# Reworked issue order in a four-piece hybrid-mixer kernel: queued weight-remainder stores, earlier loads of parked projections, more yield points in the side strands, and changed ordering around the first look-ahead norm

A Trainium2 kernel in Tile, reviewed for correctness before it was run.

## The reference

~~~python
import math
import jax, jax.numpy as jnp
from jax import lax
import numpy as np
D_MODEL = 1024
BATCH = 1
SEQ = 2048
DEPTH = 1
DEC_BATCH = 8
DEC_SEQ = 1
PAST_LEN = 16384
PAGE_SIZE = 128
MIX = D_MODEL
GROUP_W = MIX // 4
GM_HEADS = 4
GM_HEAD_DIM = GROUP_W // GM_HEADS
GM_CHUNK = 128
SSM_CH = 16
SSM_GROUPS = GROUP_W // SSM_CH
SSM_P = 64
CONV_W = 3
WKV_N = 64
WKV_HEADS = GROUP_W // WKV_N
LORA_W = 32
LORA_A = 32
LORA_G = 64
D_TM = 3 * GROUP_W + LORA_W + LORA_A + LORA_G
IN_COLS = 6 * GROUP_W + D_TM
IN_SPLITS = [GROUP_W * i for i in range(1, 7)]
TM_SPLITS = [GROUP_W, 2 * GROUP_W, 3 * GROUP_W, 3 * GROUP_W + LORA_W, 3 * GROUP_W + LORA_W + LORA_A]
D_FF = -(-(8 * D_MODEL) // (3 * 256)) * 256
NORM_EPS = 1e-6
GM_LN_EPS = 1e-5
WKV_LN_EPS = 64e-5
kernel_name = 'hybrid_gmlp_s5_conv_rwkv7_step'
def rmsnorm(x, g):
    xf = x.astype(jnp.float32)
    y = xf * lax.rsqrt(jnp.mean(xf * xf, axis=-1, keepdims=True) + NORM_EPS) * g.astype(jnp.float32)
    return y.astype(x.dtype)
def chunk_gmlp(zu, zv, ln_g, ln_b, ws, bs):
    bsz, t, _ = zu.shape
    u = jax.nn.gelu(zu)
    vf = jax.nn.gelu(zv.astype(jnp.float32))
    mu = jnp.mean(vf, axis=-1, keepdims=True)
    var = jnp.mean(jnp.square(vf - mu), axis=-1, keepdims=True)
    vn = ((vf - mu) * lax.rsqrt(var + GM_LN_EPS) * ln_g.astype(jnp.float32)
          + ln_b.astype(jnp.float32)).astype(zu.dtype)
    tc = min(t, GM_CHUNK)
    nc = t // tc
    wm = ws[:, :tc, :tc] * jnp.tril(jnp.ones((tc, tc), ws.dtype))
    vc = vn.reshape(bsz, nc, tc, GM_HEADS, GM_HEAD_DIM)
    s = jnp.einsum('hts,bcshd->bcthd', wm, vc) + jnp.transpose(bs[:, :tc])[None, None, :, :, None]
    return u * s.reshape(bsz, t, GROUP_W).astype(zu.dtype), vn
def s5_ssm(zu, s_re0, s_im0, a_re, a_im, log_dt, b_re, b_im, c_re, c_im, d, glu_w, glu_b):
    f32 = jnp.float32
    bsz, t, _ = zu.shape
    u = zu.astype(f32).reshape(bsz, t, SSM_GROUPS, SSM_CH)
    lam_re = jnp.minimum(a_re.astype(f32), -1e-4)
    lam_im = a_im.astype(f32)
    dt = jnp.exp(log_dt.astype(f32))
    mag = jnp.exp(lam_re * dt)
    lb_re = mag * jnp.cos(lam_im * dt)
    lb_im = mag * jnp.sin(lam_im * dt)
    den = lam_re * lam_re + lam_im * lam_im
    f_re = ((lb_re - 1.0) * lam_re + lb_im * lam_im) / den
    f_im = (lb_im * lam_re - (lb_re - 1.0) * lam_im) / den
    br, bi = b_re.astype(f32), b_im.astype(f32)
    bb_re = f_re[..., None] * br - f_im[..., None] * bi
    bb_im = f_re[..., None] * bi + f_im[..., None] * br
    bu_re = jnp.einsum('btgh,gph->tbgp', u, bb_re)
    bu_im = jnp.einsum('btgh,gph->tbgp', u, bb_im)
    a_r = jnp.broadcast_to(lb_re, (t, 1, SSM_GROUPS, SSM_P))
    a_i = jnp.broadcast_to(lb_im, (t, 1, SSM_GROUPS, SSM_P))
    def combine(e1, e2):
        a1r, a1i, b1r, b1i = e1
        a2r, a2i, b2r, b2i = e2
        return (a2r * a1r - a2i * a1i, a2r * a1i + a2i * a1r,
                a2r * b1r - a2i * b1i + b2r, a2r * b1i + a2i * b1r + b2i)
    pa_r, pa_i, sr, si = lax.associative_scan(combine, (a_r, a_i, bu_re, bu_im), axis=0)
    s0r = s_re0.astype(f32)[None]
    s0i = s_im0.astype(f32)[None]
    st_re = pa_r * s0r - pa_i * s0i + sr
    st_im = pa_r * s0i + pa_i * s0r + si
    y = (jnp.einsum('tbgp,ghp->btgh', st_re, c_re.astype(f32))
         - jnp.einsum('tbgp,ghp->btgh', st_im, c_im.astype(f32))
         + d.astype(f32) * u)
    y = jax.nn.gelu(y.reshape(bsz, t, GROUP_W))
    out = y * jax.nn.sigmoid(y @ glu_w.astype(f32) + glu_b.astype(f32))
    return out.astype(zu.dtype), st_re[-1], st_im[-1]
def short_conv(zx, zb, zc, buf, conv_w, conv_b):
    t = zx.shape[1]
    z = zc * zx
    zp = jnp.concatenate([buf.astype(z.dtype), z], axis=1)
    y = conv_b + sum(conv_w[j] * zp[:, j:j + t] for j in range(CONV_W))
    return zb * y, zp[:, t:]
def rwkv7(zd, prev, s0, mu, w0, w2, a0, a2, g2, k_k, k_a, r_k, ln_g, ln_b):
    f32 = jnp.float32
    bsz, t, _ = zd.shape
    zprev = jnp.concatenate([prev[:, None, :].astype(zd.dtype), zd[:, :-1]], axis=1)
    zs = zd + mu * (zprev - zd)
    r, k, v, xw, xa, xg = jnp.split(zs, TM_SPLITS, axis=-1)
    w = -jax.nn.softplus(-(w0 + jnp.tanh(xw) @ w2).astype(f32)) - 0.5
    decay = jnp.exp(-jnp.exp(w))
    a = jax.nn.sigmoid((a0 + xa @ a2).astype(f32))
    g = (jax.nn.sigmoid(xg) @ g2).astype(f32)
    hs = (bsz, t, WKV_HEADS, WKV_N)
    rf = r.astype(f32).reshape(hs)
    kf = k.astype(f32).reshape(hs)
    vf = v.astype(f32).reshape(hs)
    ah = a.reshape(hs)
    dh = decay.reshape(hs)
    kk = kf * k_k.astype(f32).reshape(WKV_HEADS, WKV_N)
    kk = kk / jnp.maximum(jnp.linalg.norm(kk, axis=-1, keepdims=True), 1e-12)
    kf = kf * (1.0 + (ah - 1.0) * k_a.astype(f32).reshape(WKV_HEADS, WKV_N))
    a_vec = -kk
    b_vec = kk * ah
    def step(S, inp):
        r_t, d_t, k_t, v_t, a_t, b_t = inp
        sa = jnp.einsum('bhvk,bhk->bhv', S, a_t)
        S = (S * d_t[:, :, None, :] + sa[..., None] * b_t[:, :, None, :]
             + v_t[..., None] * k_t[:, :, None, :])
        return S, jnp.einsum('bhvk,bhk->bhv', S, r_t)
    xs = tuple(jnp.moveaxis(q, 1, 0) for q in (rf, dh, kf, vf, a_vec, b_vec))
    S, o = lax.scan(step, s0.astype(f32), xs)
    o = jnp.moveaxis(o, 0, 1)
    m = jnp.mean(o, axis=-1, keepdims=True)
    var = jnp.mean(jnp.square(o - m), axis=-1, keepdims=True)
    on = ((o - m) * lax.rsqrt(var + WKV_LN_EPS) * ln_g.astype(f32).reshape(WKV_HEADS, WKV_N)
          + ln_b.astype(f32).reshape(WKV_HEADS, WKV_N))
    bonus = jnp.sum(rf * kf * r_k.astype(f32), axis=-1, keepdims=True) * vf
    out = (on + bonus).reshape(bsz, t, GROUP_W) * g
    return out.astype(zd.dtype), zd[:, -1], S
def setup_inputs(seed: int = 0) -> dict:
    key = jax.random.key(seed)
    ks = iter(jax.random.split(key, 64))
    f32 = jnp.float32
    def nrm(shape, scale):
        return jax.random.normal(next(ks), shape, f32) * scale
    def gain(shape):
        return 1.0 + nrm(shape, 0.02)
    def unif(shape, lo, hi):
        return jax.random.uniform(next(ks), shape, f32, lo, hi)
    L, G, P, H, N = DEPTH, SSM_GROUPS, SSM_P, WKV_HEADS, WKV_N
    return {
        'x_prompt': nrm((BATCH, SEQ, D_MODEL), 1.0),
        'x_sample': nrm((DEC_BATCH, DEC_SEQ, D_MODEL), 1.0),
        'state_wkv': nrm((L, DEC_BATCH, H, N, N), 0.3),
        'state_shift': nrm((L, DEC_BATCH, D_TM), 1.0),
        'state_ssm_re': nrm((L, DEC_BATCH, G, P), 0.3),
        'state_ssm_im': nrm((L, DEC_BATCH, G, P), 0.3),
        'state_conv': nrm((L, DEC_BATCH, CONV_W - 1, GROUP_W), 1.0),
        'norm1_g': gain((L, D_MODEL)),
        'w_in': nrm((L, D_MODEL, IN_COLS), D_MODEL ** -0.5),
        'gm_ln_g': gain((L, GROUP_W)),
        'gm_ln_b': nrm((L, GROUP_W), 0.02),
        'gm_ws': nrm((L, GM_HEADS, GM_CHUNK, GM_CHUNK), GM_CHUNK ** -0.5),
        'gm_bs': gain((L, GM_HEADS, GM_CHUNK)),
        'ssm_a_re': -0.5 + nrm((L, G, P), 0.01),
        'ssm_a_im': math.pi * jnp.arange(P, dtype=f32) + nrm((L, G, P), 0.01),
        'ssm_log_dt': unif((L, G, P), math.log(1e-3), math.log(1e-1)),
        'ssm_b_re': nrm((L, G, P, SSM_CH), (2 * SSM_CH) ** -0.5),
        'ssm_b_im': nrm((L, G, P, SSM_CH), (2 * SSM_CH) ** -0.5),
        'ssm_c_re': nrm((L, G, SSM_CH, P), P ** -0.5),
        'ssm_c_im': nrm((L, G, SSM_CH, P), P ** -0.5),
        'ssm_d': nrm((L, G, SSM_CH), 1.0),
        'ssm_glu_w': nrm((L, GROUP_W, GROUP_W), GROUP_W ** -0.5),
        'ssm_glu_b': nrm((L, GROUP_W), 0.02),
        'conv_w': nrm((L, CONV_W, GROUP_W), CONV_W ** -0.5),
        'conv_b': nrm((L, GROUP_W), 0.02),
        'tm_mu': unif((L, D_TM), 0.0, 1.0),
        'tm_w0': unif((L, GROUP_W), -6.0, -1.0),
        'tm_w2': nrm((L, LORA_W, GROUP_W), 0.1 * LORA_W ** -0.5),
        'tm_a0': nrm((L, GROUP_W), 0.1),
        'tm_a2': nrm((L, LORA_A, GROUP_W), 0.1 * LORA_A ** -0.5),
        'tm_g2': nrm((L, LORA_G, GROUP_W), LORA_G ** -0.5),
        'tm_k_k': 0.85 + nrm((L, GROUP_W), 0.02),
        'tm_k_a': gain((L, GROUP_W)),
        'tm_r_k': nrm((L, H, N), 0.1),
        'tm_ln_g': gain((L, GROUP_W)),
        'tm_ln_b': nrm((L, GROUP_W), 0.02),
        'w_out': nrm((L, MIX, D_MODEL), 0.5 * MIX ** -0.5),
        'norm2_g': gain((L, D_MODEL)),
        'ffn_w_gu': nrm((L, D_MODEL, 2 * D_FF), D_MODEL ** -0.5),
        'ffn_w_down': nrm((L, D_FF, D_MODEL), 0.5 * D_FF ** -0.5),
        'norm_f_g': gain((D_MODEL,)),
    }
def reference(x_prompt, x_sample, state_wkv, state_shift, state_ssm_re, state_ssm_im, state_conv,
              norm1_g, w_in, gm_ln_g, gm_ln_b, gm_ws, gm_bs,
              ssm_a_re, ssm_a_im, ssm_log_dt, ssm_b_re, ssm_b_im, ssm_c_re, ssm_c_im, ssm_d,
              ssm_glu_w, ssm_glu_b, conv_w, conv_b,
              tm_mu, tm_w0, tm_w2, tm_a0, tm_a2, tm_g2, tm_k_k, tm_k_a, tm_r_k, tm_ln_g, tm_ln_b,
              w_out, norm2_g, ffn_w_gu, ffn_w_down, norm_f_g):
    def run_layer(x, l, wkv0, shift0, sre0, sim0, conv0):
        h = rmsnorm(x, norm1_g[l])
        z = h @ w_in[l]
        zau, zav, zbu, zcx, zcb, zcc, zd = jnp.split(z, IN_SPLITS, axis=-1)
        ya, v_rows = chunk_gmlp(zau, zav, gm_ln_g[l], gm_ln_b[l], gm_ws[l], gm_bs[l])
        yb, s_re, s_im = s5_ssm(zbu, sre0, sim0, ssm_a_re[l], ssm_a_im[l], ssm_log_dt[l],
                                ssm_b_re[l], ssm_b_im[l], ssm_c_re[l], ssm_c_im[l], ssm_d[l],
                                ssm_glu_w[l], ssm_glu_b[l])
        yc, conv_new = short_conv(zcx, zcb, zcc, conv0, conv_w[l], conv_b[l])
        yd, shift_new, wkv_new = rwkv7(zd, shift0, wkv0, tm_mu[l], tm_w0[l], tm_w2[l], tm_a0[l],
                                       tm_a2[l], tm_g2[l], tm_k_k[l], tm_k_a[l], tm_r_k[l],
                                       tm_ln_g[l], tm_ln_b[l])
        x = x + jnp.concatenate([ya, yb, yc, yd], axis=-1) @ w_out[l]
        gate, up = jnp.split(rmsnorm(x, norm2_g[l]) @ ffn_w_gu[l], 2, axis=-1)
        x = x + (jax.nn.silu(gate) * up) @ ffn_w_down[l]
        return x, wkv_new, shift_new, s_re, s_im, conv_new, v_rows
    bp = x_prompt.shape[0]
    dtp = x_prompt.dtype
    xp, xs = x_prompt, x_sample
    wkv_p, wkv_s, sh_p, sh_s, re_p, re_s, im_p, im_s, cv_p, cv_s, chv_s = ([] for _ in range(11))
    for l in range(DEPTH):
        xp, a1, a2, a3, a4, a5, _ = run_layer(
            xp, l,
            jnp.zeros((bp, WKV_HEADS, WKV_N, WKV_N), dtp),
            jnp.zeros((bp, D_TM), dtp),
            jnp.zeros((bp, SSM_GROUPS, SSM_P), dtp),
            jnp.zeros((bp, SSM_GROUPS, SSM_P), dtp),
            jnp.zeros((bp, CONV_W - 1, GROUP_W), dtp))
        wkv_p.append(a1); sh_p.append(a2); re_p.append(a3); im_p.append(a4); cv_p.append(a5)
        xs, b1, b2, b3, b4, b5, b6 = run_layer(
            xs, l, state_wkv[l], state_shift[l], state_ssm_re[l], state_ssm_im[l], state_conv[l])
        wkv_s.append(b1); sh_s.append(b2); re_s.append(b3); im_s.append(b4); cv_s.append(b5)
        chv_s.append(b6)
    y_prompt = rmsnorm(xp, norm_f_g)
    y_sample = rmsnorm(xs, norm_f_g)
    return (y_prompt, y_sample,
            jnp.stack(wkv_p), jnp.stack(wkv_s),
            jnp.stack(sh_p), jnp.stack(sh_s),
            jnp.stack(re_p), jnp.stack(re_s),
            jnp.stack(im_p), jnp.stack(im_s),
            jnp.stack(cv_p), jnp.stack(cv_s),
            jnp.stack(chv_s))
_first_inputs = setup_inputs
def setup_inputs(seed=0):
    import zlib
    import numpy as np
    out = dict(_first_inputs(seed))
    spreads = {}
    factors = {'gm_ln_g': 7.774,
     'gm_ln_b': 7.625,
     'gm_bs': 8.0,
     'ssm_a_re': 16.876,
     'ssm_glu_b': 64.0,
     'conv_b': 8.0,
     'tm_w2': 8.0,
     'tm_ln_g': 33.96,
     'tm_ln_b': 35.165,
     'norm2_g': 6.909,
     'ssm_c_re': 3.092,
     'ssm_c_im': 3.281,
     'ssm_glu_w': 2.988,
     'tm_r_k': 2.876}
    for name, (base, spread) in spreads.items():
        noise = np.random.default_rng([zlib.crc32(name.encode()), seed]).standard_normal(out[name].shape)
        drawn = base * np.exp(spread * noise) if base else spread * noise
        out[name] = __import__('jax').numpy.asarray(drawn.astype(out[name].dtype))
    for name, factor in factors.items():
        out[name] = (out[name] * factor).astype(out[name].dtype)
    return out
_narrow_inputs = setup_inputs
def setup_inputs(seed=0):
    out = dict(_narrow_inputs(seed))
    wider = {'gm_ln_g': 3.14,
     'gm_ln_b': 3.14,
     'gm_bs': 4.69,
     'ssm_a_re': 4.54,
     'ssm_glu_b': 5.12,
     'conv_b': 4.72}
    for name, times in wider.items():
        mean = out[name].mean()
        out[name] = (mean + times * (out[name] - mean)).astype(out[name].dtype)
    return out
_drawn_inputs = setup_inputs
def setup_inputs(seed=0):
    import zlib
    import numpy as np
    out = dict(_drawn_inputs(seed))
    spreads = {}
    factors = {'ssm_glu_w': 2.883}
    for name, (base, spread) in spreads.items():
        noise = np.random.default_rng([zlib.crc32(name.encode()), seed]).standard_normal(out[name].shape)
        drawn = base * np.exp(spread * noise) if base else spread * noise
        out[name] = __import__('jax').numpy.asarray(drawn.astype(out[name].dtype))
    for name, factor in factors.items():
        out[name] = (out[name] * factor).astype(out[name].dtype)
    return out
~~~

## The kernel before

This version passed the check below.

Parts that the change does not touch are left out, as marked.

~~~python
import math
from contextlib import ExitStack
import concourse.bass as bass
import concourse.tile as tile
from concourse import mybir
from concourse._compat import with_exitstack
F32 = mybir.dt.float32
F32R = mybir.dt.float32r
BF16 = mybir.dt.bfloat16
I32 = mybir.dt.int32
AF = mybir.ActivationFunctionType
ALU = mybir.AluOpType
PSUM = bass.MemoryType.PSUM
DRAM = bass.MemoryType.DRAM
P = 128
KT = 8
FT = 22
NS = 8
TP = 512
TW = TP + NS
CH = 32
EPS = 1e-6
LN_EPS = 1e-5
WKV_EPS = 64e-5
EM = math.exp(-0.5)
PV = {}
# ... lines 27 to 32 left out
NPV = _o
def bview(t):
    return t.bitcast(BF16).rearrange("p (n two) -> p n two", two=2)[:, :, 1]
class Split:
    def __init__(self, hi, lo, n):
        self.hi, self.lo = hi, lo
        self.bf = bview(hi)
# ... lines 40 to 49 left out
def trunk(ctx: ExitStack, tc: tile.TileContext, I, O):
    nc = tc.nc
    V, S, G, T = nc.vector, nc.scalar, nc.gpsimd, nc.tensor
    npiece = I["xq"].shape[0]
    last = npiece - 1
    const = ctx.enter_context(tc.tile_pool(name="const", bufs=1))
    ring = ctx.enter_context(tc.tile_pool(name="ring", bufs=1))
    wpool = ctx.enter_context(tc.tile_pool(name="wpool", bufs=2))
    gz = ctx.enter_context(tc.tile_pool(name="gz", bufs=6))
    npool = ctx.enter_context(tc.tile_pool(name="npool", bufs=1))
    gen = ctx.enter_context(tc.tile_pool(name="gen", bufs=9))
    rw = ctx.enter_context(tc.tile_pool(name="rw", bufs=1))
    sm = ctx.enter_context(tc.tile_pool(name="sm", bufs=16))
    st_p = ctx.enter_context(tc.tile_pool(name="st", bufs=3))
    mm = ctx.enter_context(tc.tile_pool(name="mm", bufs=4, space=PSUM))
    mx = ctx.enter_context(tc.tile_pool(name="mx", bufs=3, space=PSUM))
    ms = ctx.enter_context(tc.tile_pool(name="ms", bufs=1, space=PSUM))
    dr = ctx.enter_context(tc.tile_pool(name="dr", bufs=1, space=DRAM))
# ... lines 68 to 73 left out
    anchors = {}
    class hp:
        def __init__(self, o):
            self.o = o
# ... lines 78 to 84 left out
    class Strand:
        def __init__(self, gen, prio, wait=0.0, norm=False):
            self.gen, self.prio, self.wake, self.over = gen, prio, now[0] + wait, False
            self.norm, self.loose = norm, False
            strands.append(self)
        def step(self):
            with ExitStack() as es:
                es.enter_context(hp(self.prio))
                for a in () if self.loose else anchors.values():
                    es.enter_context(tc.issue_after(a.ins))
                d = next(self.gen, None)
            if d is None:
# ... lines 97 to 106 left out
    def finish(*ts):
        while any(not t.over for t in ts):
            for t in [t for t in strands if t in ts or t.norm]:
                if not t.over:
                    t.step()
    def wait_for(*cond):
        while not all(c() for c in cond):
            yield 4
    def nm(s):
        uid[0] += 1
        return f"{s}_{uid[0]}"
    def gt():
        return gen.tile([P, 528], F32, tag="g", name=nm("g"))
    def zt_(n="z"):
        return gz.tile([P, 528], F32, tag="t", name=nm(n))
    def st16():
        return sm.tile([P, 16], F32, tag="s", name=nm("s"))
    def mmt():
        return mm.tile([P, 512], F32, tag="m", name=nm("m"))
    def mxt():
        return mx.tile([P, 512], F32, tag="x", name=nm("x"))
    def mst():
        return ms.tile([P, 512], F32, tag="ms", name=nm("ms"))
    def cload(name, shape, src=None):
        t = const.tile(shape, F32, name="c_" + name)
        nc.sync.dma_start(t, I[name] if src is None else src)
        return t
    def blocks(q):
# ... lines 135 to 137 left out
    SM = 1
# ... lines 139 to 146 left out
    with hp(60000):
        pv = const.tile([P, NPV], F32, name="c_pv")
# ... lines 149 to 158 left out
    with hp(60000):
        pre = sm.tile([P, 16], F32, tag="s", name="pre")
        V.memset(pre[:, :1], 1.0)
        act(pre[:, 1:2], pre[:, 0:1], AF.Sqrt)
    half = const.tile([P, 3, 2], F32, name="half")
    V.tensor_scalar(half[:, 0], cols("w0"), 0.5, None, op0=ALU.mult)
    V.tensor_scalar(half[:, 1], cols("a0"), 0.5, None, op0=ALU.mult)
    V.tensor_scalar(half[:, 2], cols("gb"), 0.5, None, op0=ALU.mult)
    kb = const.tile([P, 5], F32, name="kb")
    for i, v in enumerate((EPS, LN_EPS, WKV_EPS, -0.25 * EM, 1.0)):
        V.memset(kb[:, i : i + 1], v)
    lod = dr.tile([186, P, 512], BF16, name="lod")
    rests = {}
    cast = [None]
    def weights(keys, when=None):
        parts = [[] for _ in keys]
        for i, (key, pl) in [(i, x) for i in range(2) for x in zip(keys, parts)]:
            src = I[key[0]]
            for n in key[1:]:
                src = src[n]
            seen = (key, i) in rests
            if not seen:
                rests[key, i] = len(rests)
            kept_lo = lod[rests[key, i]]
            with hp(when[i] if when else HP):
                raw = wpool.tile([P, TW], F32, tag="raw", bufs=3, name=nm("raw"))[:, :512]
                nc.sync.dma_start(raw, src[:, 512 * i : 512 * i + 512])
                hi = wpool.tile([P, 512], F32R, tag="hi", bufs=5, name=nm("wh"))
                lo = wpool.tile([P, 512], BF16, tag="lo", bufs=5, name=nm("wl"))
                cast[0] = S.copy(hi, raw)
                if seen:
                    nc.sync.dma_start(lo, kept_lo)
                else:
                    V.tensor_tensor(lo, raw, hi.bitcast(F32), op=ALU.subtract)
                    nc.scalar.dma_start(kept_lo, lo)
            pl.append(Split(hi, lo, P))
        return [Weight(p) for p in parts]
    def weight(*key):
        return weights([key])[0]
    HP = 8000
    EP = 8000
    LOW = 2500
    def ring_tile(side):
        hi = ring.tile([P, KT * TW], F32R, tag=f"hi{side}", name=nm("rh"))
        lo = ring.tile([P, KT * TW], BF16, tag=f"lo{side}", name=nm("rl"))
        return Split(hi, lo, TW)
    def put(dst, k, c0, n, src, scale=1.0):
        hi, _, lo = dst.at(k)
        if scale == 1.0:
            S.copy(hi[:, c0 : c0 + n], src)
            V.tensor_tensor(lo[:, c0 : c0 + n], src, hi[:, c0 : c0 + n].bitcast(F32), op=ALU.subtract)
        else:
            act(hi[:, c0 : c0 + n], src, AF.Copy, scale=scale)
            V.scalar_tensor_tensor(lo[:, c0 : c0 + n], src, scale, hi[:, c0 : c0 + n].bitcast(F32),
                                   op0=ALU.mult, op1=ALU.subtract)
    def mmg(jobs, cuts=()):
        run = [(i, ps, blk, w, x) for ps, blk, pairs in jobs for i, (w, x) in enumerate(pairs)]
        runs = [run[a:b] for a, b in zip([0, *cuts], [*cuts, len(run)])]
        ends = {id(ps): len(pairs) - 1 for ps, _, pairs in jobs}
        for run in runs:
            for i, ps, blk, (wh, _, _), (xh, _, _) in run:
# ... lines 220 to 233 left out
    def at_():
        return pools[1].tile([P, TW], F32R, tag="ah", name=nm("at")).bitcast(F32) if pools else zt_("at")
    def squares(xk, w, new=at_, fast=False, prio=None):
        acc = npool.tile([P, TW], F32, tag="rs", bufs=2, name=nm("rs"))
        late = None
        for k in range(KT):
            if k == 0:
                act(acc[:, :w], xk(k), AF.Square)
                continue
            x = xk(k)
            sq = new()
            with hp(offs[0] if prio is None else prio):
                act(sq[:, :w], x, AF.Square)
            if fast != 2 and (not fast or k < 5):
# ... lines 248 to 256 left out
    def ms_free():
        yield from wait_for(lambda: not mslock[0])
    def rms(rs, w, E_=G, pst=mst, gap=40):
        nw = w // P
        starts = [P * b for b in range(nw)] + ([w - P] if w % P else [])
        nb = len(starts)
        if pst is mst:
            yield from ms_free()
# ... lines 265 to 269 left out
        rt = npool.tile([P, 8], F32, tag="rt", bufs=2, name=nm("rt"))
# ... lines 271 to 275 left out
        newton(r, mc, EPS, st16()[:, :nb], E_)
        yield gap
        for c0 in [P * b for b in range(nw)] + ([P * nw] if nw < nb else []):
            n = min(P, w - c0)
# ... lines 280 to 289 left out
        yield (rt, ps)
    class Rms:
        def __init__(self, rs, w, E_=G, pst=mst, gap=40, wait=0.0, prio=0):
            self.rs = rs
            def go():
                for x in rms(rs, w, E_, pst, gap):
                    if isinstance(x, tuple):
                        self.rt, self.ps = x
                    else:
                        yield x
            self.strand = Strand(go(), prio, wait, True)
        def done(self):
            finish(self.strand)
            return self.rs
    def put_gain(dst, k, w, x, g):
        hi, _, lo = dst.at(k)
        act(hi[:, :w], x, AF.Copy, scale=col(g, k))
        V.scalar_tensor_tensor(lo[:, :w], x, col(g, k), hi[:, :w].bitcast(F32), op0=ALU.mult, op1=ALU.subtract)
    def norm0():
        h = ring_tile(0)
        xs = []
        for i in range(2):
            with hp((50000, 25000)[i]):
                t = rw.tile([P, 4 * TP], F32, tag=f"big{i}", name=nm("x0"))
                for k in range(4):
                    xs.append(t[:, TP * k : TP * k + TP])
                    nc.sync.dma_start(xs[-1], I["xq"][0, :, 4 * i + k, :TP])
        for k in range(KT):
            put_gain(h, k, TP, xs[k], "n1")
        with hp(18000):
            return h, squares(lambda k: xs[k], TP, at_, 2)
    def norm1(q):
        w = zwidth(q)
        h = ring_tile(1)
        xs = []
        big = [rw.tile([P, 4 * TW], F32, tag=f"big{i}", name=nm("x1")) for i in range(2)] if q == 1 else []
        def xk(k):
            if big:
                t = big[k // 4][:, TW * (k % 4) : TW * (k % 4) + TW]
            elif pools:
                t = pools[2].tile([P, TW], F32, tag=f"xm{k}", name=nm("x"))
            else:
                t = zt_("x")
            nc.sync.dma_start(t[:, :w], I["xq"][q, :, k, :w])
            put_gain(h, k, w, t[:, :w], "n1")
            xs.append(t)
            return t[:, :w]
        return h, Rms(squares(xk, w, lambda: xs[-1], True, MP), w, V, prio=MP, wait=64, gap=48)
    early = [weights([("wz", 0)], (60000, 49999))[0]]
    with hp(20000):
        h, acc0 = norm0()
    first = Rms(acc0, TP, V, wait=60, prio=18000)
    rs0 = acc0[:, :TP]
    glu = cload("glu", [P, 2, 256])
    lora = cload("lora", [P, 256])
    bsb = cload("bsb", [P, 2, P])
    scm = cload("scm", [P, 192])
    iblk = cload("iblk", [P, 64])
    wst = const.tile([P, 4, P], F32, name="wst")
# ... lines 349 to 355 left out
    zc = const.tile([P, 7], F32, name="zc")
    G.memset(zc, 0.0)
    cc = const.tile([P, 2, 2], F32, name="cc")
    G.memset(cc, 0.0)
    sc5 = const.tile([P, 2, 8], F32, name="sc5")
    G.memset(sc5, 0.0)
    RB = rw.tile([P, 2176], F32, name="RB")
    BD = rw.tile([P, 8, P], F32, name="BD")
    Y = rw.tile([P, 8, P], F32, name="Y")
# ... lines 365 to 372 left out
    vs = const.tile([P, 256], F32, name="vs")
    def inv_():
        return rw.tile([P, 256], F32, tag="inv", name=nm("inv"))
    U5 = rw.tile([P, 8, P], F32, name="U5")
    U5s = rw.tile([P, 8, 2 * NS], F32, name="U5s")
    G.memset(U5s, 0.0)
    zss = const.tile([P, 7, NS], F32, name="zss")
    sch = const.tile([P, KT * NS], F32R, name="sch")
    scl = const.tile([P, KT * NS], BF16, name="scl")
    def kept(t, k0=0, k1=KT):
        return t.rearrange("p (k n) -> p k n", k=KT)[:, k0:k1, t.shape[-1] // KT - NS :]
    state = [st_p.tile([P, 2, 64], F32, tag="st", name="st0")]
    G.memset(state[0], 0.0)
    dl = dr.tile([32, 32, 32], F32, name="dl")
    dx = dr.tile([32, 32, 32], F32, name="dx")
    zdr = dr.tile([3, 20, P, TW], F32, name="zdr")
    parked = set()
    def gate_bias():
        yield from ms_free()
# ... lines 392 to 399 left out
    s5_e = dr.tile([8, P, 256], F32, name="s5_e")
    s5_f = dr.tile([8, P, 384], F32, name="s5_f")
    s5_q = dr.tile([4, P, 512], F32, name="s5_q")
    s5c = const.tile([P, 3, 8], F32, name="s5c")
    s5s = const.tile([P, 2, 8], F32, name="s5s")
    def s5_setup():
        with ExitStack() as c2:
            A = c2.enter_context(tc.tile_pool(name="s5a", bufs=1))
            def t8():
                return A.tile([P, 8], F32, name=nm("t8"))
# ... lines 410 to 420 left out
            MAGIC = 12582912.0
# ... lines 422 to 426 left out
            def exp(x):
# ... lines 428 to 443 left out
                ki = A.tile([P, 8], I32, name=nm("ki"))
# ... lines 445 to 447 left out
            TWO_PI = 2.0 * math.pi
# ... lines 449 to 469 left out
            raw = A.tile([P, 3, 8], F32, name="s5raw")
            nc.sync.dma_start(raw, I["s5l"])
            bc = A.tile([P, 4, 8, 16], F32, name="s5bc")
            nc.sync.dma_start(bc, I["s5bc"])
            dd = A.tile([P, 8], F32, name="s5dd")
# ... lines 475 to 510 left out
            tmp = A.tile([P, 8, 16], F32, name="s5tmp")
            tmp2 = A.tile([P, 8, 16], F32, name="s5tmp2")
# ... lines 513 to 519 left out
            Gt = A.tile([P, 2, 8, 4, 16], F32, name="s5G")
# ... lines 521 to 523 left out
            Ft = A.tile([P, 2, 8, 4, 16], F32, name="s5F")
# ... lines 525 to 528 left out
            q3 = A.tile([P, 4, 64], F32, name="s5Q3")
            for g in range(2):
                q1 = A.tile([P, 2, 4, P], F32, tag="s5Q", name=f"s5Q_{g}")
# ... lines 532 to 557 left out
            for i in range(2):
                r_ = A.tile([P, 2, 7, 32], F32, name=f"s5R{i}")
                c_ = A.tile([P, 2, 32], F32, name=f"s5C{i}")
                f_ = A.tile([P, 384], F32, name=f"s5Fz{i}")
                G.memset(r_, 0.0)
                G.memset(c_, 0.0)
                G.memset(f_, 0.0)
                Rt.append(r_)
                Ct.append(c_)
                Fz.append(f_)
            yield 0
            for pr in range(8):
# ... lines 570 to 589 left out
                es = A.tile([P, 256], F32, name=nm("s5es"), tag="es", bufs=2)
# ... lines 591 to 599 left out
    def ztile(h, m, q):
        w = early.pop(0) if early else weight("wz", m)
        ps = [mmt() for _ in zblocks(q)]
        mmg([(ps, zblocks(q), [(w.at(k), h.at(k)) for k in range(KT)])], range(1, KT) if m == 0 else ())
        return ps
    def zav(h, c0, nb, rows, wv):
        ps = mmt()
        for b in range(nb):
# ... lines 608 to 610 left out
            for k in range(KT):
                wk = wv[k // 4].parts[k % 4 // 2]
                s = slice((k % 2) * 256, (k % 2) * 256 + 256)
                pairs.append(([x[:, c] for x in h.at(k)], [wk.hi[:, s], wk.bf[:, s], wk.lo[:, s]]))
            mmg([([out], [(0, 256)], pairs)])
        return ps
    def groups(q):
        return [(0, 2, P), (2, 2, P)] + ([(4, 1, NS)] if q == SM else [])
    def park(h, q, n1):
# ... lines 620 to 626 left out
        for m in range(17):
            held.append((m, ztile(h, m, q)))
            if len(held) * len(zblocks(q)) == 4 or n1.strand.over:
                n1.done()
                for x in held:
# ... lines 632 to 638 left out
        for g, (b0, nb, rows) in enumerate(groups(q)):
# ... lines 640 to 644 left out
            nc.scalar.dma_start(zdr[q - 1, 17 + g, :rows, : 256 * nb], t[:rows, : 256 * nb])
        parked.add(q)
    ahead0 = []
    def zload(h, m, q, off=0):
        if q in parked:
            t = zt_()
            nc.sync.dma_start(t[:, off : off + zwidth(q)], zdr[q - 1, m, :, : zwidth(q)])
            return t
        p_ = ahead0.pop(0) if ahead0 else ztile(h, m, q)[0]
        if m < 2:
            t, p_ = p_, p_[:, 1:]
# ... lines 656 to 659 left out
    def zrw(h, q):
        w = zwidth(q)
        zs = rw.tile([P, 7, TP], F32, tag="zs", name=nm("zs"))
        if q == 0:
            for m in range(4):
                ahead0.append(ztile(h, m, q)[0])
                if m < 2:
                    t = zt_()
                    S.copy(t[:, 1 : TP + 1], ahead0[m])
                    ahead0[m] = t
            first.done()
        for m in range(7):
            z1 = zload(h, m, q, 1)
            S.copy(z1[:, 0:1], zc[:, m : m + 1])
            S.copy(zc[:, m : m + 1], z1[:, TP : TP + 1])
            dz = zt_()
            (G if q and m else V).tensor_tensor(dz[:, :TP], z1[:, 0:TP], z1[:, 1 : TP + 1], op=ALU.subtract)
            V.scalar_tensor_tensor(zs[:, m, :TP], dz[:, :TP], col("mu", m), z1[:, 1 : TP + 1],
                                   op0=ALU.mult, op1=ALU.add)
            if q == SM:
                d8 = st16()
                zq = z1[:, TP + 1 : TP + 1 + NS]
                V.tensor_tensor(d8[:, :NS], shs[:, m], zq, op=ALU.subtract)
                V.scalar_tensor_tensor(zss[:, m], d8[:, :NS], col("mu", m), zq, op0=ALU.mult, op1=ALU.add)
# ... lines 684 to 688 left out
                    V.tensor_scalar(t[64:128], t[64:128], 0.5, 0.5, op0=ALU.mult, op1=ALU.add)
        if q == last:
            nc.scalar.dma_start(O["shp"], zc)
        return zs
    def zrest(h, q, take):
        w = zwidth(q)
        E = V if q == 0 else G
        for j in range(2):
            zt = zload(h, 7 + j, q)
            for pr in range(4):
                src = zt[32 * pr : 32 * pr + 32, :TP].rearrange("p (c s) -> p c s", s=4)
                if q in parked:
                    yield 12
                for s in range(4):
                    e = (S.copy, V.tensor_copy)[s % 2]
                    e(U5[32 * s : 32 * s + 32, 4 * j + pr], src[:, :, s])
                if q == SM:
                    zq = zt[32 * pr : 32 * pr + 32, TP:TW]
                    S.copy(U5s[0:32, 4 * j + pr, 0:NS], zq)
                    S.copy(U5s[96:128, 4 * j + pr, NS : 2 * NS], zq)
        def gate(j):
            ut = zload(h, 15 + j, q)
            act(ut[:, :w], ut[:, :w], AF.Gelu_apprx_tanh)
            return ut
        ys = []
        for j in range(2):
            if q in parked:
                yield 12
            zx = zload(h, 9 + j, q)
            zz = zload(h, 11 + j, q, 2)
            S.copy(zz[:, 0:2], cc[:, j])
            V.tensor_tensor(zz[:, 2 : 2 + w], zz[:, 2 : 2 + w], zx[:, :w], op=ALU.mult)
            S.copy(cc[:, j], zz[:, TP : TP + 2])
            y = zt_()
            V.tensor_scalar(y[:, :TP], zz[:, 2 : TP + 2], col("cw", 4 + j), col("cb", j), op0=ALU.mult, op1=ALU.add)
            for i in (0, 1):
                V.scalar_tensor_tensor(y[:, :TP], zz[:, i : TP + i], col("cw", 2 * i + j), y[:, :TP],
                                       op0=ALU.mult, op1=ALU.add)
            if q == SM:
                zq = zz[:, TP + 2 : TP + 2 + NS]
                V.tensor_scalar(y[:, TP:TW], zq, col("cw", 4 + j), col("cb", j), op0=ALU.mult, op1=ALU.add)
                for i in (0, 1):
                    V.scalar_tensor_tensor(y[:, TP:TW], cbuf[:, j, i], col("cw", 2 * i + j), y[:, TP:TW],
                                           op0=ALU.mult, op1=ALU.add)
                nc.scalar.dma_start(O["cvs"][:, j, 0], cbuf[:, j, 1])
                nc.scalar.dma_start(O["cvs"][:, j, 1], zq)
            if q in parked:
                yield 12
            zb = zload(h, 13 + j, q)
            E.tensor_tensor(y[:, :w], y[:, :w], zb[:, :w], op=ALU.mult)
            ys.append(y)
        if q == last:
            nc.scalar.dma_start(O["cvp"], cc)
        if q not in parked:
            wv = [weight("wv", i) for i in range(2)]
        vn = []
        for g, (b0, nb, rows) in enumerate(groups(q)):
            if q in parked:
                yield 12
            vt = zt_() if rows == P else vs
            n = 256 * nb
            if q in parked:
                nc.sync.dma_start(vt[:rows, :n], zdr[q - 1, 17 + g, :rows, :n])
                act(vt[:rows, :n], vt[:rows, :n], AF.Gelu_apprx_tanh)
            else:
                ps = zav(h, b0 * P, nb, rows, wv)
                for b in range(nb):
                    act(vt[:, b * 256 : b * 256 + 256], ps[:, b * 256 : b * 256 + 256],
                        AF.Gelu_apprx_tanh, scale=first.rt[:, b0 + b : b0 + b + 1])
            for b in range(nb):
                vb = vt[:rows, b * 256 : b * 256 + 256]
                bn = st16()
                V.bn_stats(bn[:rows, 0:6], vb)
                V.bn_aggr(bn[:rows, 6:8], bn[:rows, 0:6])
                act(bn[:rows, 8:9], bn[:rows, 7:8], AF.Sqrt, bias=kb[:rows, 1:2])
                V.reciprocal(bn[:rows, 8:9], bn[:rows, 8:9])
                newton(bn[:rows, 8:9], bn[:rows, 7:8], LN_EPS, bn[:rows, 9:10], E if rows == P else V)
                V.tensor_scalar(vb, vb, bn[:rows, 6:7], bn[:rows, 8:9], op0=ALU.subtract, op1=ALU.mult)
                if rows < P:
                    for i, op in enumerate((ALU.mult, ALU.add)):
                        aff = pools[0].tile([P, 256], F32, tag="me", name=nm("aff"))[:rows]
                        nc.sync.dma_start(aff, I["lnr"][:, 256 * i : 256 * i + 256])
                        E.tensor_tensor(vb, vb, aff, op=op)
                vn.append(vb)
        uu = [] if q in parked else [gate(j) for j in range(2)]
        yield 0
        cct = take()
        for j in range(2):
            put(cct, 4 + j, 0, w, ys[j][:, :w])
        yield 116
        for j in range(2):
            yield from ms_free()
            ps = mst()
            for c in range(4):
                for hh in range(2):
                    T.matmul(ps[64 * hh : 64 * hh + 64, c * P : c * P + P],
                             lhsT=vn[c][:, 128 * j + 64 * hh : 128 * j + 64 * hh + 64], rhs=wst[:, 2 * j + hh],
                             start=True, stop=True)
            ya = zt_()
            V.scalar_tensor_tensor(ya[:, :TP].rearrange("p (c t) -> p c t", c=4),
                                   ps.rearrange("p (c t) -> p c t", c=4), col("gg", j),
                                   bsb[:, j].unsqueeze(1).to_broadcast([P, 4, P]), op0=ALU.mult, op1=ALU.add)
            if q == SM:
                yield 12
                yield from ms_free()
                pt = mst()
                T.matmul(pt[:, :NS], lhsT=vn[4][:, 128 * j : 128 * j + 128], rhs=ident[:NS, :NS], start=True, stop=True)
                V.tensor_scalar(ya[:, TP:TW], pt[:, :NS], col("ws0", j), col("bs0", j), op0=ALU.mult, op1=ALU.add)
            E.tensor_tensor(ya[:, :w], ya[:, :w], (gate(j) if q in parked else uu[j])[:, :w], op=ALU.mult)
            put(cct, j, 0, w, ya[:, :w])
            yield 12
        if q == SM:
            nc.scalar.dma_start(O["chv"], vn[4])
    def s5(q, yg, groups):
        w = zwidth(q)
        for pg in groups:
            if pg % 2 == 0:
                yg.append(gt())
            pp = slice(2 * pg, 2 * pg + 2)
            def v2(x):
# ... lines 809 to 812 left out
            for i in range(2):
                me = pools[0].tile([P, 256], F32, tag="me", name=nm("me"))
                nc.sync.dma_start(me, s5_e[2 * pg + i])
                mes.append(me)
            for i in range(2):
                mf = pools[0].tile([P, 384], F32, tag="mf", name=nm("mf"))
                nc.sync.dma_start(mf, s5_f[2 * pg + i])
                mfs.append(mf)
            yield 20
            yield from ms_free()
# ... lines 823 to 831 left out
            if q == SM:
# ... lines 833 to 839 left out
                ns = sm.tile([P, 48], F32, tag="ns", bufs=2, name=nm("ns"))
# ... lines 841 to 887 left out
            for i in range(2):
                row = 32 * (2 * (pg % 2) + i)
                dst = yg[pg // 2][row : row + 32, :TP].rearrange("p (c t) -> p c t", t=4)
                for t in range(4):
                    act(dst[:, :, t], py[32 * t : 32 * t + 32, P * i : P * i + P], AF.Gelu_apprx_tanh)
                if q == SM:
                    act(yg[pg // 2][row : row + 32, TP:TW], py[:32, 256 + 8 * i : 256 + 8 * i + 8], AF.Gelu_apprx_tanh)
# ... lines 895 to 915 left out
    def none():
        return iter(())
    def rw_elem(zs, c0, n, new, dview, pst, shape=lambda x: x, first=False, free=none):
        kz = zs[:, 1:3, c0 : c0 + n]
        def v2(x):
# ... lines 921 to 1028 left out
    def rw_b(z):
# ... lines 1030 to 1041 left out
        uv = rw.tile([P, 16, 64], F32, tag="uv", name=nm("uv"))
# ... lines 1043 to 1052 left out
        sc = rw.tile([P, 4 * TW], F32, tag="big0", name=nm("sc"))[:, :2048].rearrange("p (m t) -> p m t", m=16)
        bt = rw.tile([P, 4 * TW], F32, tag="big1", name=nm("bt"))[:, :2048].rearrange("p (m t) -> p m t", m=16)
# ... lines 1055 to 1106 left out
    def rw_c(z):
        q, hf, n, pvw, uv, sc, bt = (z[k] for k in "q hf n pvw uv sc bt".split())
        gap = 10
        for c in range(8):
            old = state[0]
            new = st_p.tile([P, 2, 64], F32, tag="st", name=nm("st"))
            stl = st_p.tile([P, 2, 64], F32, tag="stl", bufs=2, name=nm("stl"))
            z_ = st_p.tile([P, 64], F32, tag="z", bufs=2, name=nm("z"))
# ... lines 1115 to 1214 left out
    def outphase(cct, q):
        w = width(q)
        xm = [pools[2].tile([P, TW], F32, tag=f"xm{m}", name=nm("xm")) for m in range(KT)]
# ... lines 1218 to 1225 left out
    def norm2(xm, q):
        w = width(q)
        h2 = ring_tile(1)
        packed = ring.tile([P, KT * TW], BF16, tag="lo0", name=nm("rb")) if q == last else None
        def xk(k):
            put_gain(h2, k, w, xm[k][:, :w], "n2")
            if q == last:
                s_ = slice(k * TW, k * TW + TW)
                V.tensor_copy(packed[:, s_], h2.bf[:, s_])
            return xm[k][:, :w]
        scale = Rms(squares(xk, w, at_, True), w, V, prio=2 * RP, wait=48)
        if q == last:
            h2.bf = packed
        return h2, scale
    def ffn(h2, scale, xm, q):
        w = width(q)
        bl = blocks(q)
        FC = 2
# ... lines 1244 to 1253 left out
        def gated(pss):
            scale.done()
            with hp(EP):
                t, gp, gr = zt_("ft"), zt_("gp"), zt_("gr")
                ah = pools[1].tile([P, TW], F32R, tag="ah", name=nm("ah"))
                al = pools[1].tile([P, TW], BF16, tag="al", name=nm("al"))
# ... lines 1260 to 1270 left out
            if q == last:
                ab = gen.tile([P, 2 * 528], BF16, tag="g", name=nm("ab"))[:, :TW]
                with hp(EP):
                    V.tensor_copy(ab, x.bf)
                x.bf = ab
            return x
        def down(fs, acts, ws, bl):
            g = 2
            for m0 in range(0, KT, g):
                jobs = [([mmt() for _ in bl], bl, [(w.at(m), a.at(0)) for w, a in zip(ws, acts)])
                        for m in range(m0, m0 + g)]
                mmg(jobs)
                with hp(EP):
                    for m, (ps, _, _) in zip(range(m0, m0 + g), jobs):
                        for p_, (c0, n) in zip(ps, bl):
# ... lines 1286 to 1290 left out
        for f0 in range(0, FT, FC):
            fs = list(range(f0, f0 + FC))
            acts = []
            for i, f in enumerate(fs):
                ahead = f == 0 and len(bl) == 1
                pss = kept_up.pop() if kept_up else up(f)
                if ahead:
                    kept_up.append(up(1))
                acts.append(gated(pss))
                if i == 0 and prev is not None:
                    down(*prev, wdown(prev[0]), bl)
# ... lines 1302 to 1309 left out
        for c0, n in bl:
            down(*prev, wd, [(c0, n)])
            with hp(2 * RP):
                parts.append(final_squares(xm, c0, n))
        for (c0, n), acc in zip(bl, parts):
            final_part(xm, acc, c0, n)
    finals = []
    def final(xm, q):
        w = width(q)
        def xk(k):
            return xm[k][:, :w]
        acc = squares(xk, w)
        ts = [gt() for _ in range(KT)]
        for k, t in enumerate(ts):
            act(t[:, :w], xk(k), AF.Copy, scale=col("nf", k))
        n = Rms(acc, w, prio=2 * RP, wait=100)
        def out():
            yield from wait_for(lambda: n.strand.over)
            for k, t in enumerate(ts):
                (G if k % 2 else V).tensor_tensor(t[:, :w], t[:, :w], acc[:, :w], op=ALU.mult)
                nc.scalar.dma_start(O["yq"][q, :, k], t[:, :w])
        finals.append(Strand(out(), RP))
    late_k = (2, 4, 6)
    def final_squares(xm, c0, w):
        def xk(k):
            return xm[k][:, c0 : c0 + w]
        if c0 == 0:
            act(st16()[:, :1], xk(0)[:, :1], AF.Sqrt, scale=0.0, bias=kb[:, 0:1])
        return squares(xk, w, zt_, True)
    def final_part(xm, acc, c0, w):
        def xk(k):
            return xm[k][:, c0 : c0 + w]
        for k in late_k:
            act(xk(k), xk(k), AF.Copy, scale=col("nf", k))
        n = Rms(acc, w, V, mmt)
        rs, ps = n.done(), n.ps
        for k in range(KT):
            if k in late_k:
                G.tensor_tensor(xk(k), xk(k), rs[:, :w], op=ALU.mult)
            else:
                V.scalar_tensor_tensor(xk(k), xk(k), col("nf", k), ps[:, :w], op0=ALU.mult, op1=ALU.mult)
            nc.sync.dma_start(O["yl"][:, k, c0 : c0 + w], xk(k))
    RP, MP = 4000, 3500
    class Mix:
# ... lines 1354 to 1358 left out
        def columns(self):
            with hp(MP):
                self.zs = zrw(self.h, self.q)
        def start(self, wait=0):
            self.rw = Strand(self.rwkv(), RP, wait)
        def start_rest(self, wait=0):
            self.ot = Strand(self.others(), MP, wait)
        def take(self):
            if self.cct is None:
                self.cct = ring_tile(0)
            return self.cct
        def rwkv(self):
            q = self.q
            yield from wait_for(lambda: all(f.over for f in finals))
            z0 = yield from rw_a(q, 0, self.zs)
            yield from rw_b(z0)
            yield 24
            z1 = yield from rw_a(q, 1, self.zs)
            yield 90
            yield from rw_c(z0)
            yield from wait_for(lambda: self.cct is not None)
            yield from rw_d(z0, self.cct)
            yield from rw_b(z1)
            self.half = True
            yield 210
            yield from rw_c(z1)
            yield from wait_for(lambda: self.s5_over)
            yield from rw_d(z1, self.cct)
        def rest(self):
            yield from zrest(self.h, self.q, self.take)
        def others(self):
            if self.q == 0:
                tables = s5_setup()
                next(tables)
# ... lines 1393 to 1395 left out
                pools.append(ctx.enter_context(tc.tile_pool(name="s5p", bufs=2)))
                pools.append(ctx.enter_context(tc.tile_pool(name="apool", bufs=3)))
                pools.append(ctx.enter_context(tc.tile_pool(name="xm", bufs=1)))
            else:
                yield from self.rest()
            yield from wait_for(lambda: self.half)
            for pg in range(4):
                yield from s5(self.q, self.yg, [pg])
            yield from s5_end(self.q, self.yg, self.cct)
            if self.q == SM:
                S.copy(kept(sch, 0, 6), kept(self.cct.hi, 0, 6))
                S.copy(kept(scl, 0, 6), kept(self.cct.lo, 0, 6))
            self.s5_over = True
            if self.q == last:
                yield 10
                yield from rw_samples()
                S.copy(kept(self.cct.hi), kept(sch))
                S.copy(kept(self.cct.lo), kept(scl))
        def done(self):
            finish(self.rw, self.ot)
            return self.cct
    m = Mix(0, h)
    m.columns()
    with hp(MP):
        ahead = norm1(1)
    m.start()
    with hp(MP):
        m.gm2 = m.rest()
        next(m.gm2)
    for q in range(1, npiece):
        with hp(2 * RP):
            h, n1 = ahead if q == 1 else norm1(q)
        if q == 1:
            m.start_rest(30)
        with hp(2 * RP):
            park(h, q, n1)
    m.done()
    for q in range(npiece):
        nx = Mix(q + 1) if q < last else None
        if nx:
            nx.columns()
            nx.start(36)
        with hp(2 * RP):
            xm = outphase(m.cct, q)
            h2, scale = norm2(xm, q)
# ... lines 1441 to 1445 left out
        if q < last:
            with hp(2 * RP):
                final(xm, q)
        m = nx
    finish(*strands)
    nc.scalar.dma_start(O["wkvp"], state[0])
def layout(x):
    import numpy as np
    f = np.float32
    A = {k: np.asarray(v) for k, v in x.items()}
    L = lambda n: A[n][0]
    out = {}
    xp, xs = A["x_prompt"][0], A["x_sample"][:, 0]
    npiece = xp.shape[0] // TP
    def piece(rows):
        return rows.T.reshape(KT, P, -1).transpose(1, 0, 2)
    out["xq"] = np.stack([piece(np.concatenate([xp[TP * q : TP * q + TP], xs])) for q in range(npiece)])
    def mtile(w):
        return w.reshape(KT, P, P).transpose(1, 0, 2).reshape(P, KT * P)
# ... lines 1465 to 1478 left out
    perm = [6, 2, 3, 0, 1, 4, 5]
    rep = lambda v: np.repeat(v, 64).reshape(2, P).T
    pvp = {
        "mu": c(L("tm_mu"))[:, perm], "n1": c(L("norm1_g")), "n2": c(L("norm2_g")), "nf": c(A["norm_f_g"]),
# ... lines 1483 to 1506 left out
    out["iblk"] = np.tile(np.eye(64, dtype=f), (2, 1))
# ... lines 1508 to 1514 left out
    out["s5d"] = np.tile(L("ssm_d").reshape(8, 32).T, (4, 1))
    sg = lambda n: gp(L(n).transpose(1, 2, 0))
    out["s50"] = np.stack([sg("state_ssm_re"), sg("state_ssm_im")], 1)
    out["shs"] = np.ascontiguousarray(L("state_shift").T.reshape(7, P, NS).transpose(1, 0, 2)[:, perm])
# ... lines 1519 to 1528 left out
def unlayout(o):
# ... lines 1530 to 1539 left out
    ss = o["shs"][:, inv].transpose(2, 1, 0).reshape(1, NS, 896)
    fp = lambda r: o["ssp"][:, r].T.reshape(1, 1, 16, 64)
    fs = lambda r: o["sss"][:, r].transpose(2, 1, 0).reshape(1, NS, 16, 64)
    cp = o["cvp"].transpose(2, 1, 0).reshape(1, 1, 2, 256)
# ... lines 1544 to 1547 left out
def kernel(**inputs):
# ... lines 1549 to 1553 left out
    I = {k: nc.dram_tensor("in_" + k, v.shape, mybir.dt.from_np(v.dtype), kind="ExternalInput").ap()
         for k, v in arrays.items()}
    O = {k: nc.dram_tensor("out_" + k, s, F32, kind="ExternalOutput").ap() for k, s in outs(npiece).items()}
# ... lines 1557 to 1561 left out
~~~

## The change

The change aims to keep the Scalar and Vector queues from standing behind transfers that have not landed. Stores of the bf16 weight remainders are queued and issued behind a later weight cast. Parked projection tiles are loaded ahead of use, in `zrest` with yields between each load and its first reader. The look-ahead norm for piece 1 is ordered after the last weight cast and sums its squares the way `norm0` does, and the two long waits of the recurrent strand become negative so that the following step is not tied to the anchors.

~~~diff
--- before.py
+++ after.py
@@ -169,8 +169,16 @@
         V.memset(kb[:, i : i + 1], v)
     lod = dr.tile([186, P, 512], BF16, name="lod")
     rests = {}
     cast = [None]
+    stores = []
+    def store(dst, src):
+        stores.append((dst, src))
+    def flush(keep=0):
+        while len(stores) > keep:
+            dst, src = stores.pop(0)
+            with tc.issue_after(cast[0].ins):
+                nc.scalar.dma_start(dst, src)
     def weights(keys, when=None):
         parts = [[] for _ in keys]
         for i, (key, pl) in [(i, x) for i in range(2) for x in zip(keys, parts)]:
             src = I[key[0]]
@@ -185,13 +193,14 @@
                 nc.sync.dma_start(raw, src[:, 512 * i : 512 * i + 512])
                 hi = wpool.tile([P, 512], F32R, tag="hi", bufs=5, name=nm("wh"))
                 lo = wpool.tile([P, 512], BF16, tag="lo", bufs=5, name=nm("wl"))
                 cast[0] = S.copy(hi, raw)
+                flush(0 if seen else 2)
                 if seen:
                     nc.sync.dma_start(lo, kept_lo)
                 else:
                     V.tensor_tensor(lo, raw, hi.bitcast(F32), op=ALU.subtract)
-                    nc.scalar.dma_start(kept_lo, lo)
+                    store(kept_lo, lo)
             pl.append(Split(hi, lo, P))
         return [Weight(p) for p in parts]
     def weight(*key):
         return weights([key])[0]
@@ -333,9 +342,9 @@
             nc.sync.dma_start(t[:, :w], I["xq"][q, :, k, :w])
             put_gain(h, k, w, t[:, :w], "n1")
             xs.append(t)
             return t[:, :w]
-        return h, Rms(squares(xk, w, lambda: xs[-1], True, MP), w, V, prio=MP, wait=64, gap=48)
+        return h, Rms(squares(xk, w, lambda: xs[-1], 2, MP), w, V, prio=MP, wait=64, gap=48)
     early = [weights([("wz", 0)], (60000, 49999))[0]]
     with hp(20000):
         h, acc0 = norm0()
     first = Rms(acc0, TP, V, wait=60, prio=18000)
@@ -667,10 +676,14 @@
                     t = zt_()
                     S.copy(t[:, 1 : TP + 1], ahead0[m])
                     ahead0[m] = t
             first.done()
+        lead = 2 if q in parked else 0
+        z1s = [zload(h, m, q, 1) for m in range(lead)]
         for m in range(7):
-            z1 = zload(h, m, q, 1)
+            if m + lead < 7:
+                z1s.append(zload(h, m + lead, q, 1))
+            z1 = z1s[m]
             S.copy(z1[:, 0:1], zc[:, m : m + 1])
             S.copy(zc[:, m : m + 1], z1[:, TP : TP + 1])
             dz = zt_()
             (G if q and m else V).tensor_tensor(dz[:, :TP], z1[:, 0:TP], z1[:, 1 : TP + 1], op=ALU.subtract)
@@ -694,8 +707,10 @@
         w = zwidth(q)
         E = V if q == 0 else G
         for j in range(2):
             zt = zload(h, 7 + j, q)
+            if q in parked:
+                yield 12
             for pr in range(4):
                 src = zt[32 * pr : 32 * pr + 32, :TP].rearrange("p (c s) -> p c s", s=4)
                 if q in parked:
                     yield 12
@@ -707,16 +722,20 @@
                     S.copy(U5s[0:32, 4 * j + pr, 0:NS], zq)
                     S.copy(U5s[96:128, 4 * j + pr, NS : 2 * NS], zq)
         def gate(j):
             ut = zload(h, 15 + j, q)
+            if q in parked:
+                yield 12
             act(ut[:, :w], ut[:, :w], AF.Gelu_apprx_tanh)
             return ut
         ys = []
         for j in range(2):
             if q in parked:
                 yield 12
             zx = zload(h, 9 + j, q)
             zz = zload(h, 11 + j, q, 2)
+            if q in parked:
+                yield 16
             S.copy(zz[:, 0:2], cc[:, j])
             V.tensor_tensor(zz[:, 2 : 2 + w], zz[:, 2 : 2 + w], zx[:, :w], op=ALU.mult)
             S.copy(cc[:, j], zz[:, TP : TP + 2])
             y = zt_()
@@ -731,11 +750,11 @@
                     V.scalar_tensor_tensor(y[:, TP:TW], cbuf[:, j, i], col("cw", 2 * i + j), y[:, TP:TW],
                                            op0=ALU.mult, op1=ALU.add)
                 nc.scalar.dma_start(O["cvs"][:, j, 0], cbuf[:, j, 1])
                 nc.scalar.dma_start(O["cvs"][:, j, 1], zq)
+            zb = zload(h, 13 + j, q)
             if q in parked:
-                yield 12
-            zb = zload(h, 13 + j, q)
+                yield 16
             E.tensor_tensor(y[:, :w], y[:, :w], zb[:, :w], op=ALU.mult)
             ys.append(y)
         if q == last:
             nc.scalar.dma_start(O["cvp"], cc)
@@ -748,8 +767,9 @@
             vt = zt_() if rows == P else vs
             n = 256 * nb
             if q in parked:
                 nc.sync.dma_start(vt[:rows, :n], zdr[q - 1, 17 + g, :rows, :n])
+                yield 16
                 act(vt[:rows, :n], vt[:rows, :n], AF.Gelu_apprx_tanh)
             else:
                 ps = zav(h, b0 * P, nb, rows, wv)
                 for b in range(nb):
@@ -769,9 +789,11 @@
                         aff = pools[0].tile([P, 256], F32, tag="me", name=nm("aff"))[:rows]
                         nc.sync.dma_start(aff, I["lnr"][:, 256 * i : 256 * i + 256])
                         E.tensor_tensor(vb, vb, aff, op=op)
                 vn.append(vb)
-        uu = [] if q in parked else [gate(j) for j in range(2)]
+        uu = []
+        for j in range(0 if q in parked else 2):
+            uu.append((yield from gate(j)))
         yield 0
         cct = take()
         for j in range(2):
             put(cct, 4 + j, 0, w, ys[j][:, :w])
@@ -793,9 +815,13 @@
                 yield from ms_free()
                 pt = mst()
                 T.matmul(pt[:, :NS], lhsT=vn[4][:, 128 * j : 128 * j + 128], rhs=ident[:NS, :NS], start=True, stop=True)
                 V.tensor_scalar(ya[:, TP:TW], pt[:, :NS], col("ws0", j), col("bs0", j), op0=ALU.mult, op1=ALU.add)
-            E.tensor_tensor(ya[:, :w], ya[:, :w], (gate(j) if q in parked else uu[j])[:, :w], op=ALU.mult)
+            if q in parked:
+                uu.append((yield from gate(j)))
+            E.tensor_tensor(ya[:, :w], ya[:, :w], uu[j][:, :w], op=ALU.mult)
+            if q in parked:
+                yield 10
             put(cct, j, 0, w, ya[:, :w])
             yield 12
         if q == SM:
             nc.scalar.dma_start(O["chv"], vn[4])
@@ -1373,15 +1399,15 @@
             z0 = yield from rw_a(q, 0, self.zs)
             yield from rw_b(z0)
             yield 24
             z1 = yield from rw_a(q, 1, self.zs)
-            yield 90
+            yield -90
             yield from rw_c(z0)
             yield from wait_for(lambda: self.cct is not None)
             yield from rw_d(z0, self.cct)
             yield from rw_b(z1)
             self.half = True
-            yield 210
+            yield -210
             yield from rw_c(z1)
             yield from wait_for(lambda: self.s5_over)
             yield from rw_d(z1, self.cct)
         def rest(self):
@@ -1415,9 +1441,9 @@
             finish(self.rw, self.ot)
             return self.cct
     m = Mix(0, h)
     m.columns()
-    with hp(MP):
+    with hp(MP), tc.issue_after(cast[0].ins):
         ahead = norm1(1)
     m.start()
     with hp(MP):
         m.gm2 = m.rest()
~~~

## The check

The check is the build for the chip, then a run in the instruction-level simulator with its race detector on. The run must end, and the outputs must be finite and agree with the reference within bounds. The ways it can end:

A. it passes
B. a data race: two accesses to the same memory (SBUF, PSUM or DRAM) that nothing orders, a PSUM bank conflict among them
C. a semaphore race: a wait that different increments can meet, or an increment or clear that is not ordered with a wait and can change what the wait sees
D. deadlock or hang: instructions wait on each other for ever, whether the build finds the cycle, the simulator stops, or the run times out
E. NaN or inf turns up in an output or on the way
F. wrong values: finite, but they differ from the reference by more than the check allows
G. a read of memory that was never written or still holds another tile's data, or an access out of bounds
H. the build refuses the kernel: no space, an operand or instruction that the hardware rules do not allow, or a check of the builder such as low-precision accumulation
I. the chip stops the program with an error

## The review, before the run

The main risk is slot lifetime. More tiles now live across yields, and one store is traced later than before.

**Deferred remainder stores.** Store n is appended after cast n. It leaves the queue at cast n+3 through `flush(0 if seen else 2)`, or earlier if a seen weight comes first. The `lo` tag has `bufs=5`, so `lo` n+5 is first written after store n is traced. The edge to `cast[0].ins` points to an instruction traced earlier. For its `hi` slot, cast n+3 needs only `hi` n-2 released, which belongs to matmuls already traced. No cycle forms.

**Reading the remainder back.** When `seen` holds, `flush(0)` runs before `nc.sync.dma_start(lo, kept_lo)`. Every write to `lod` is therefore traced before its read. `lod` is a DRAM tile, so Tile orders the pair. A store left pending at the end would belong to a remainder nobody reads again.

**`zrw` with `lead = 2`.** At most three `z1` tiles and one `dz` are live, against `bufs=6`. For m = 5 and 6 no further load is made, and `z1s[m]` exists. With `lead = 0` the list grows once per trip, as before. The list itself does not pin slots, since a release depends on accesses.

**`zrest`, the place deserving least trust.** Tag "t" has six slots, and `gated` takes three (`ft`, `gp`, `gr`). Tiles held by the strand at its yields are:
- `zx`, `zz` plus the first `y`: 3.
- Both `y` plus `zb`: 3.
- At the new `yield 16` in group 1, both `ys` and both `vt`: 4.
- For q = 1 those four persist over 16 + 12 + 16 units, against 12 before.
- Inside `gate`, two `vt`, `ya` and `ut`: 4.

With four held, the last tile of one `gated` may have to wait for a strand release. The releasing work is the `put` of `ys`, or the Gelu on `ut` followed by the multiply. Neither allocates a "t" tile, so in-tag order does not close a cycle.

A cycle could form if the release were ordered, through an anchor, behind work, such as a weight cast, that itself needs the waiting activation. The code that sets the anchors and the clock is not shown. If one unit is one matmul, an `up` is about 48 units and a full `down` also about 48. Then 44 units reach at most the next one of these after that `gated`. The `hi` slots for the casts before it are freed by matmuls that do not use the waiting activation. If the unit were a three-matmul group, the margin for q = 1 would be thin. The old code already crossed a yield with four held and passed.

**`gate` as a generator.** Both call sites use `yield from`. For q = 0 it yields nothing, so `next(m.gm2)` still stops at `yield 0`. `uu[j]` is appended before use in both branches.

**PSUM.** The `ms` bank is never held across a new yield. `ps` and `pt` are read into `ya` in the step that writes them.

**`norm1` with `fast` 2.** All later squares take the branch that k ≥ 5 already took with the in-place `xs[-1]` tiles. `put_gain` reads x before the square overwrites it. The sum only changes order. One held partial plus one current tile matches the old peak.

**`issue_after(cast[0].ins)` around `norm1(1)`.** The edge binds Scalar instructions to a cast traced before them. Nothing before that cast needs `norm1`. The `Rms` strand is only created there; its steps are traced later, outside the block.

**Negative yields.** `Strand` already has `loose`, which drops the anchors, and the sign most likely selects it in the part not shown. Only scheduling edges disappear; the data edges remain.

**Space, shapes, dtypes.** There are no new pools, tags or operand forms. `vs` is loaded and read in the same order, now with a yield between.

Chances: A 0.73, B 0.02, C 0.01, D 0.14, E 0.01, F 0.03, G 0.03, H 0.02, I 0.01.

Forecast: A

## The result

The version passed the check. It also gave the right result on a Trainium2 chip.

## Which parts matter

Each of these was run through the same check:

- the change without its part at lines 193 to 672 (from `nc.scalar.dma_start(kept_lo, lo)`) of the kernel before: passed the check

## Why

The whole version passed. The variant that keeps the old code at lines 193 to 672 also passed, so the later edits do not depend on the queued stores, on the `zrw` lead or on the changed square sum. No run takes the other parts out one at a time, so what follows about them comes from the code.

**Queued stores.** `flush` runs before the new `store`, so with `flush(2)` the first store leaves at the fourth cast: store n is traced at cast n+3. The tag has `bufs=5`, so its slot is next wanted by `lo` n+5, two weight parts later. The edge from `tc.issue_after(cast[0].ins)` points to a cast already traced. A larger `keep` would eat that margin. At 5, store n would be traced only after the write of `lo` n+5, which needs its slot (not run).

**Reading a remainder back.** `flush(0 if seen else 2)` stands before `nc.sync.dma_start(lo, kept_lo)`, so every pending write to `lod` is traced before any load from it, and Tile orders the pair. With a plain `flush(2)`, the last two stores would stay in the queue once no new remainder came. Loading either one again would read DRAM that was never written (not run).

**Slots of tag "t".** There are six.
- `zrw` needs at most three `z1` tiles and one `dz`, and contains no yield.
- For a parked piece, `zrest` holds most at its yields while both `ys` and both `vt` are live, which is four. Piece 0 is not parked: at its `yield 0` both `ys`, both `vt` and the two tiles in `uu`, whose allocation is in lines left out, are held together, as before the change. For q = 1 the third group uses `vs` and adds none.
- Inside `gate` the four are two `vt`, `ya` and `ut`.

The next steps that free some of them are `put` of the `ys`, and the Gelu followed by the multiply, which frees `ut`. They need no new "t" tile, so they do not themselves wait for a slot of this tag. The two `vt` stay until the matmuls of the second `ya` trip, and `put` also needs the ring slot behind `take()`. Two more tiles held across those yields would fill the pool while `gated` still needs three of its own (not run).

**The one `ms` bank.** `ms` has `bufs=1`. In each `ya` trip the matmuls into `ps` and the `scalar_tensor_tensor` that reads it are traced in one step, and `pt` is handled the same way. The new `yield from gate(j)` and `yield 10` come after those reads. A yield between the matmul and the read would let another strand ask for the bank while the first tile's reader was not yet traced (not run).

**Generator form.** Both calls are `(yield from gate(j))`, so `uu[j]` is a tile. For q = 0 the yield inside `gate` is skipped, and `next(m.gm2)` still stops at `yield 0`. A bare `gate(j)` would put a generator object in the list, and `uu[j][:, :w]` would fail while the kernel was being built (not run).

**`norm1`.** `xk` calls `put_gain` before the square overwrites `xs[-1]`, so the in-place square destroys nothing that is still needed. The outer `issue_after` binds Scalar work to a cast that came earlier.

**Not settled.** How a strand treats a negative yield is in omitted lines. The pass shows that the run with `yield -90` and `yield -210` ended, with no race found and the outputs within the bounds. The length of one yield unit is not shown either, so the spare margin in `zrest` has no measured size.

## On a chip

The run on a Trainium2 chip also gave the right result, so for these inputs the values are not in doubt. The store of a remainder and its later reload still rest on a completion wait, because the Trainium skill's page "DMA: Bandwidth & Descriptors" says that queue order alone does not order two DMAs; Tile supplies that wait from the accesses to `lod`. Nothing shown says whether the engines stall less than before.

## The review in hindsight

The forecast was right. The deciding steps were counts: store n traced at cast n+3 against five `lo` slots, `flush(0)` ahead of every reload, and at most four of six "t" slots held at any yield of a parked piece. The review's list leaves out piece 0, which by the code holds more at `yield 0`, as it did before. The remark that the freeing steps allocate no "t" tile removed one path to a deadlock; a path through the anchors could not be closed from the printed lines.

The weaker step is "If one unit is one matmul, an `up` is about 48 units", together with its thin-margin alternative. The unit is defined in lines left out, so that arithmetic could not confirm or refute anything; it may account for part of the 0.14 on D. The reading of the negative yields as the `loose` switch was marked as likely; it remains unconfirmed.

## What to carry to other kernels

When a store is moved later in the code, count how many allocations of its source tag come between its old place and its new one, and compare with `bufs`. Check also that every reload of the stored data drains the queue first, including the entries left when no new store arrives. When yields are added to a strand, list the tiles held at each new yield and check whether the steps that free them need a further slot from the same pool or wait on anything else that the held tiles block, and whether a one-buffer PSUM tile is read before the next yield.
